# A change to a kernel

A Trainium2 kernel in raw Bass. Each change is traced through the code before it is run; then its result is given, and at the end why.

## The inputs

From the reference program:

~~~python
D_MODEL = 1024
BATCH = 1
SEQ = 256
DEPTH = 2
N_A_LAYERS = DEPTH // 2
N_B_LAYERS = DEPTH - N_A_LAYERS
D_FF = ((8 * D_MODEL // 3) + 127) // 128 * 128
CONV_WIDTH = 31
HEAD_DIM = 128
N_HEADS = D_MODEL // HEAD_DIM
MOBA_BLOCK = 256
MOBA_TOPK = 3
Q_CHUNK = 32
RMS_EPS = 1e-6
LN_EPS = 1e-5
MACARON_WEIGHT = 0.5
NEG_INF = -1e30
GRID_W = 64
NORM_EPS = 1e-6
NA_HEADS = 8
NA_HEAD_DIM = 64
NA_WIDTH = NA_HEADS * NA_HEAD_DIM
NA_KH_MAX = 8
NA_KW = 16
SSD_D_INNER = D_MODEL
SSD_HEAD_DIM = 64
SSD_HEADS = SSD_D_INNER // SSD_HEAD_DIM
SSD_GROUPS = 4
SSD_STATE = 128
SSD_CONV = 4
SSD_CHUNK = 128
SSD_CONV_DIM = SSD_D_INNER + 2 * SSD_GROUPS * SSD_STATE
DT_MIN = 0.001
DT_MAX = 0.1
EVEN_SPLITS = [NA_WIDTH, 2 * NA_WIDTH, 3 * NA_WIDTH,
               3 * NA_WIDTH + SSD_D_INNER,
               3 * NA_WIDTH + SSD_D_INNER + SSD_CONV_DIM]
EVEN_IN_WIDTH = 3 * NA_WIDTH + SSD_D_INNER + SSD_CONV_DIM + 2 * SSD_HEADS
EVEN_MIX_WIDTH = NA_WIDTH + SSD_D_INNER
def setup_inputs(seed=0):
    out = dict(first_inputs(seed))
    for name, value in second_inputs(seed + 1).items():
        if name != "x":
            out[name + "_2"] = value
    return out
def setup_inputs(seed=0):
    import zlib
    import numpy as np
    out = dict(_drawn_inputs(seed))
    spreads = {}
    factors = {'ffn_norm_post': 3.133,
     'kv_norm': 3.862,
     'even_mix_norm_2': 4.556,
     'na_q_norm_2': 8.0,
     'na_k_norm_2': 8.0,
     'na_rel_bias_2': 8.0,
     'ssd_conv_b_2': 8.0,
     'ssd_D_2': 200.0,
     'ssd_out_norm_2': 6.736,
     'odd_mix_norm_2': 8.0,
     'gqa_q_norm_2': 8.0,
     'gqa_k_norm_2': 8.0,
     'ffn_norm_2': 5.234}
    for name, (base, spread) in spreads.items():
        noise = np.random.default_rng([zlib.crc32(name.encode()), seed]).standard_normal(out[name].shape)
        drawn = base * np.exp(spread * noise) if base else spread * noise
        out[name] = __import__('jax').numpy.asarray(drawn.astype(out[name].dtype))
    for name, factor in factors.items():
        out[name] = (out[name] * factor).astype(out[name].dtype)
    return out
~~~

## The kernel

This version passes the check below. Parts that the changes do not touch are left out, as marked.

~~~python
from contextlib import ExitStack
import numpy as np
import concourse.bass as bass
from concourse import mybir
F32 = mybir.dt.float32
F32R = mybir.dt.float32r
ACT = mybir.ActivationFunctionType
ALU = mybir.AluOpType
AX = mybir.AxisListType
D = 1024
FF = 2816
NJ = FF // 256
RAW = 7
HALVED = 4
RING = 5
# ... lines 16 to 83 left out
def pack_stream(i):
# ... lines 85 to 89 left out
    def rows(w, r0):
        out.append(w[r0:r0 + 256].reshape(2, 128, 1024).transpose(1, 0, 2).reshape(128, 2048))
# ... lines 92 to 149 left out
STAGES = ("a", "conv", "b", "c", "attn", "d", "even", "e", "odd", "f")
PIECES = {"a": 33, "conv": 12, "b": 33, "c": 33, "attn": 16, "d": 33, "even": 24, "e": 33, "odd": 10, "f": 33}
FIRST = {s: sum(PIECES[q] for q in STAGES[:n]) for n, s in enumerate(STAGES)}
N_PIECES = sum(PIECES.values())
ENTRY = {"a": "pre00", "conv": "mixpre0", "b": "pre01", "c": "pre10", "attn": "kv", "d": "pre11", "even": "evenmix",
         "e": "ffn0", "odd": "oddmix", "f": "ffn1"}
AFTER = {s: ENTRY[q] for s, q in zip(STAGES, STAGES[1:])}
POST = {"a": "post00", "conv": "mixpost0", "b": "post01", "c": "post10", "attn": "mixpost1", "d": "post11"}
HALF = ("a", "b", "c", "d")
# ... lines 159 to 165 stand in the diff
    return 0 < j < NJ - 2
def pair_bank(j, t):
# ... lines 168 to 176 left out
class Steps:
    def __init__(self, sem):
        self.sem, self.n, self.at = sem, 0, {}
    def __call__(self, *step, by=1):
        self.n += by
        assert self.at.setdefault(step, self.n) == self.n, step
# ... lines 183 to 188 left out
class Waits:
    def __init__(self, engine):
        self.engine, self.seen = engine, {}
    def wait_ge(self, steps, *step):
        if isinstance(self.engine, Silent):
            return
        n = steps.at[step]
        if self.seen.get(steps, 0) < n:
            self.engine.wait_ge(steps.sem, n)
            self.seen[steps] = n
# ... lines 199 to 203 left out
def build(nc, x_in, w_in, rows_in, small_in, cols_in, bias_in, taps_in, rpb_in, cst_in, out):
    ctx = ExitStack()
    with ctx:
        def sb(name, shape, dt=F32, stack=ctx):
            return stack.enter_context(nc.sbuf_tensor(name, shape, dt))
        every = []
        def steps(name):
            every.append(Steps(ctx.enter_context(nc.semaphore("s_" + name))))
            return every[-1]
        ps = ctx.enter_context(nc.psum_tensor("ps", [128, 4096], F32))
        def bank(b, n=1):
            return ps[:, 512 * b:512 * (b + n)]
        sb("gap0", [128, 224])
        with ExitStack() as same:
            raw = sb("raw", [128, RAW, 2048], F32, same)
        wl = sb("wl", [128, RAW, 2048], F32R)
        wh = sb("wh", [128, RING, 2048], F32R)
# ... lines 221 to 333 left out
        with ExitStack() as ph:
            od = Room()
            od.qg = sb("qg", [128, 2, D], F32, ph)
# ... lines 337 to 346 left out
            rooms["odd"] = attention_room("g", ph)
        with ExitStack() as ph:
            rooms["f"] = ffn_room("f", ph)
        hi, lo, lo_pool = steps("hi"), steps("lo"), steps("lo_pool")
# ... lines 351 to 355 left out
        squared, act_hi, silu, hT_hi = steps("squared"), steps("act_hi"), steps("silu"), steps("hT_hi")
        kept, exped, copied = steps("kept"), steps("exped"), steps("copied")
        act_lo, hT_lo, scaled, added, product = steps("act_lo"), steps("hT_lo"), steps("scaled"), steps("added"), steps("product")
        peaked, weighed, convolved, roped, made = steps("peaked"), steps("weighed"), steps("convolved"), steps("roped"), steps("made")
        mean, rstd, pooled = steps("mean"), steps("rstd"), steps("pooled")
        landed = [steps(f"landed{n}") for n in range(RAW)]
# ... lines 362 to 369 left out
        def split_of(p):
            return (lo_pool, p) if (p,) in lo_pool.at else (lo, p)
        def hi_part(p, k):
            return wh[:, p % RING, :].rearrange("p (k n) -> p k n", k=k)
        def lo_part(p, k):
            return wl[:, p % RAW, :].rearrange("p (k n) -> p k n", k=k)
# ... lines 376 to 382 left out
        def M_of(u, r):
            return ev.xc[:, 4 * (u % 2) + 2 * r:4 * (u % 2) + 2 * r + 2, :].rearrange("p c (u n) -> p (c u) n", u=2)
# ... lines 385 to 391 stand in the diff
            return 6 if i == 7 else 7
        def gqa_root(h):
            a = 2 * (h % 8)
            return stat(("r", "qg", h // 8), 16)[:, a:a + 2]
# ... lines 396 to 415 left out
        def spectrum_of(n):
            return n // 2, slice(512 * (n % 2), 512 * (n % 2) + 512)
# ... lines 418 to 420 left out
        class Ring:
            def __init__(self, split):
                self.split, self.next = split, 0
            def room(self, done):
                return self.next < min(done + RING, N_PIECES)
            def fill(self, most, done):
                while most and self.room(done):
                    self.need(self.next + 1)
                    most -= 1
# ... lines 430 to 433 left out
        def tensor_program(pe, on):
            emptied = {}
            def clear(*banks):
                for b in banks:
                    for s in emptied.pop(b, ()):
# ... lines 439 to 449 left out
            def project(name, p, t, b, emptied_by, act=(xTh, xTl), bias=None, mid=None, late=None):
                on.wait_ge(act_lo, name, t, 0)
                clear(b)
                emptied[b] = [emptied_by]
                if bias is not None:
                    mm(bank(b), ones2[:, :], bias, True, False)
                for half in range(2):
                    if p + half < HALVED or p + half in LO_HALVED:
                        on.wait_ge(lo, p + half, "half")
                    else:
                        on.wait_ge(*split_of(p + half))
                    H, L = hi_part(p + half, 4), lo_part(p + half, 4)
                    for k in range(4):
                        kk = 4 * half + k
                        if k == 2 and (p + half < HALVED or p + half in LO_HALVED):
                            on.wait_ge(lo, p + half)
# ... lines 466 to 471 left out
                    if t == 1:
                        m.then_inc(*multiplied(p + half))
                    elif half == 1:
                        m.then_inc(*projected(p))
                    if half == 0 and mid:
                        mid()
            def project_t(name, p, act, b0, emptied_by, mid=None):
                on.wait_ge(act_lo, name, 0, 1)
                on.wait_ge(act_lo, name, 1, 1)
                on.wait_ge(*split_of(p))
                on.wait_ge(*split_of(p + 1))
# ... lines 483 to 500 left out
            def down(stage, p, t, lhs, first, last, emptied_by, mid=None):
                on.wait_ge(*split_of(p))
# ... lines 503 to 531 left out
                def turn(j, ts):
                    b = turn_bank(j, ts[0])
                    clear(b)
                    for t in ts:
                        on.wait_ge(product, f, j, t)
                    for ft in range(2):
                        for t in ts:
                            m = pe.transpose(bank(b)[:, 256 * ft + 128 * t:256 * ft + 128 * t + 128],
                                             r.hb[:, j % 2, t, 128 * ft:128 * ft + 128], ident[:, :])
                    m.then_inc(*turned(f, j, ts[0]))
                    emptied[b] = [(hT_lo, f, j, ts[0])]
# ... lines 543 to 579 left out
            def conv():
# ... lines 581 to 646 left out
                for t in range(2):
                    for q in range(4):
# ... lines 649 to 655 left out
                        on.wait_ge(*split_of(p))
# ... lines 657 to 676 left out
                def scores(i):
                    s = 2 * i
                    clear(s, s + 1)
                    on.wait_ge(copied, "qT", i // 2, i % 2)
                    on.wait_ge(copied, "kT", i // 2, i % 2)
                    for t in range(2):
                        n = 128 * (t + 1)
                        for hh in range(2):
                            h = 2 * i + hh
                            m = mm(bank(s + hh)[:, 256 * t:256 * t + n], at.qT[:, h, 128 * t:128 * t + 128], at.kT[:, h, 0:n], True, True)
                    m.then_inc(*scored("moba", i))
                    emptied[s] = emptied[s + 1] = [(weighed, "moba", i, 1)]
                def turn(i):
                    on.wait_ge(made, "moba", i)
                    for kk in range(2):
                        b = moba_turn(i) + kk
                        clear(b)
                        for hh in range(2):
                            for t in range(kk, 2):
                                m = pe.transpose(bank(b)[:, 256 * hh + 128 * t:256 * hh + 128 * t + 128],
                                                 r.sc[:, i % 3, t, hh, 128 * kk:128 * kk + 128], ident[:, :])
                        m.then_inc(*turned("moba", i, kk))
                        emptied[b] = [(copied, "moba", i, kk)]
# ... lines 700 to 744 left out
            def even():
# ... lines 746 to 834 left out
                def scores(i):
                    clear(6, 7)
                    on.wait_ge(copied, "qk", 1, 1)
                    on.wait_ge(copied, "win")
                    for hh in range(2):
                        mm(bank(6 + hh), ev.trir[:, 0, :], spread(ev.winr[:, :], 1, 8), True, False)
                    for t in range(2):
                        for hh in range(2):
                            u = slice(64 * hh, 64 * hh + 64)
                            m = mm(bank(6 + hh)[:, 256 * t:256 * t + 256], ev.qTn[u, i, 128 * t:128 * t + 128], ev.kTn[u, i, :], False, t == 1)
                    m.then_inc(*scored("hood", i))
                    emptied[6] = emptied[7] = [(weighed, "hood", i, 1)]
                def turn(i, kk):
                    on.wait_ge(made, "hood", i)
                    b = hood_bank(i, kk)
                    clear(b)
                    for hh in range(2):
                        for t in range(2):
                            m = pe.transpose(bank(b)[:, 256 * hh + 128 * t:256 * hh + 128 * t + 128],
                                             hood_P(i)[:, t, hh, 128 * kk:128 * kk + 128], ident[:, :])
                    m.then_inc(*turned("hood", i, kk))
                    emptied[b] = [(copied, "hood", i, kk)]
                def values(i):
                    clear(5)
                    for kk in range(2):
                        on.wait_ge(copied, "hood", i, kk)
                        for hh in range(2):
                            h = 2 * i + hh
                            m = mm(bank(5)[64 * hh:64 * hh + 64, 0:256], ev.vn[:, kk, 64 * h:64 * h + 64], hood_PT(i)[:, kk, hh, :], kk == 0, kk == 1)
                    m.then_inc(*valued("hood", i))
                    emptied[5] = [(act_lo, "ohood", i)]
# ... lines 866 to 881 left out
                emptied[2] = [(copied, "dtT")]
# ... lines 883 to 888 left out
                emptied[3] = [(made, "dt")]
# ... lines 890 to 950 left out
            def odd():
                p0 = FIRST["odd"]
                r = rooms["odd"]
                def kv_part(t):
                    project("oddmix", p0, t, 2 * t, (copied, "vg", t))
                def q_part(t, late=None):
                    project("oddmix", p0 + 2, t, 1 + 2 * t, (roped, "qg", 0, t), late=late)
                def kv_turn(t):
                    on.wait_ge(roped, "kg", t)
                    clear(6 + t)
                    transposes(6 + t, [od.kd[:, t, k, :, :].rearrange("p a d -> p (a d)") for k in range(4)]).then_inc(*flipped("kg", t))
                    emptied[6 + t] = [(copied, "kTg", t)]
                def q_turn(j, t):
                    on.wait_ge(roped, "qg", j, t)
                    b = gqa_turn_bank(j, t)
                    clear(b)
                    transposes(b, [od.qg[:, t, 512 * j + 128 * k:512 * j + 128 * k + 128] for k in range(4)]).then_inc(*flipped("qg", j, t))
# ... lines 968 to 977 stand in the diff
                        m = mm3(bank(t), xTh[:, kk, t, :], xTl[:, kk, t, :], H[:, k, :], L[:, k, :], kk == 0, kk == 7)
                    if t and n % 2:
# ... lines 980 to 982 left out
                def scores(i):
                    on.wait_ge(copied, "kTg", 1)
                    on.wait_ge(copied, "qTg", i // 4, 1)
                    clear(4, 5)
                    for t in range(2):
                        for hh in range(2):
                            u = slice(64 * hh, 64 * hh + 64)
                            m = mm(bank(4 + hh)[:, 256 * t:256 * t + 256], od.qTg[u, i, 128 * t:128 * t + 128], od.kTg[u, i // 2, :], True, True)
                    m.then_inc(*scored("gqa", i))
                    emptied[4], emptied[5] = [(exped, "gqa", i, 0)], [(exped, "gqa", i, 1)]
                def turn(i, kk):
                    on.wait_ge(made, "gqa", i)
                    b = gqa_bank(i, kk)
                    clear(b)
                    for hh in range(2):
                        for t in range(2):
                            m = pe.transpose(bank(b)[:, 256 * hh + 128 * t:256 * hh + 128 * t + 128],
                                             r.sc[:, i % 3, t, hh, 128 * kk:128 * kk + 128], ident[:, :])
                    m.then_inc(*turned("gqa", i, kk))
                    emptied[b] = [(copied, "gqa", i, kk)]
                def values(i):
                    b = gqa_out(i)
                    clear(b)
                    for kk in range(2):
                        on.wait_ge(copied, "gqa", i, kk)
                        for hh in range(2):
                            m = mm(bank(b)[64 * hh:64 * hh + 64, 0:256], od.vg[:, kk, 64 * (i // 2):64 * (i // 2) + 64],
                                   r.PT[:, i % 2, kk, hh, :], kk == 0, kk == 1)
                    m.then_inc(*valued("gqa", i))
                    emptied[b] = [(act_lo, "ogqa", i)]
# ... lines 1013 to 1019 stand in the diff
                    for half in range(2):
                        u = slice(512 * half, 512 * half + 512)
                        m = mm3(bank(2 * t + half), xTh[:, i, t, :], xTl[:, i, t, :], H[:, k, u], L[:, k, u], i == 0, i == 7)
                    if t == 1 and k == 1:
                        m.then_inc(*multiplied(p))
                    elif i == 7:
                        m.then_inc(*tail("odd"))
                    if i == 7:
                        emptied[2 * t] = emptied[2 * t + 1] = [post_step("odd", t)]
# ... lines 1029 to 1056 left out
                turn(2, 0)
                out(0, 0)
                turn(2, 1)
# ... lines 1060 to 1068 stand in the diff
                out(4, 1)
                values(6)
                turn(7, 0)
# ... lines 1072 to 1078 left out
                turn_in(AFTER["odd"], 0)
                out(7, 1)
            on.wait_ge(pooled, "still")
            still = wh[:, RING - 1, :]
# ... lines 1083 to 1095 left out
            odd()
# ... lines 1097 to 1100 left out
        def tmp_free(stage, t):
            before = [q for q in STAGES[:STAGES.index(stage)] if q in POST]
            if t:
                return (squared, AFTER[stage], 0) if AFTER[stage] in LATE else (added, stage, 0)
            return (squared, ENTRY[stage], 1) if ENTRY[stage] in LATE else (added, before[-1], 1)
        def summed(stage, t):
            return (multiplied, FIRST[stage] + PIECES[stage] - 1) if t else (tail, stage)
        def filled(p, t):
            return (multiplied, p + 1) if t else (projected, p)
        def input_free(stage):
            return {"conv": (multiplied, FIRST["conv"] + 11), "attn": (multiplied, FIRST["attn"] + 15),
                    "even": (multiplied, FIRST["even"] + 23), "odd": (multiplied, FIRST["odd"] + 9)}.get(
                stage, (multiplied, ffn_cols(stage, NJ - 1) + 1) if stage in rooms else None)
        def scalar_program(act, on):
            begun = []
            def split_half(p, n):
                u, step = slice(1024 * n, 1024 * n + 1024), (p,) if n else (p, "half")
                on.wait_ge((landed if n else half_landed)[p], p)
                act.activation(wh[:, p, u], raw[:, p, u], ACT.Copy).then_inc(*hi(*step))
                begun.append((p, n))
            def split(p):
                if p < HALVED:
                    for n in range(2):
                        if (p, n) not in begun:
                            split_half(p, n)
                    return
                on.wait_ge(landed[p % RAW], p)
                if p >= RING:
                    on.wait_ge(*used(p - RING))
                act.activation(wh[:, p % RING, :], raw[:, p % RAW, :], ACT.Copy).then_inc(*hi(p))
            ring = Ring(split)
            def norm_stat(name, stage, t):
# ... lines 1133 to 1138 left out
                if name in LATE and t:
                    on.wait_ge(squared, name, 0)
                act.activation(tmp[:, :] if name in LATE else xn[:, t, :], x[:, t, :], ACT.Square, accum_out=stat(("pre", name, t))).then_inc(*squared(name, t))
            def post_stat(stage, t):
# ... lines 1143 to 1145 left out
                act.activation(tmp[:, :], bank(2 * t, 2), ACT.Square, accum_out=stat(("post", stage, t))).then_inc(*squared("post", stage, t))
# ... lines 1147 to 1178 left out
            def ffn(f, free, beside=None):
                r, name, p0 = rooms[f], ENTRY[f], FIRST[f]
                def gate(j, t):
                    on.wait_ge(*filled(ffn_cols(f, j), t))
# ... lines 1183 to 1188 left out
                def turn(j, ts):
                    b = turn_bank(j, ts[0])
                    on.wait_ge(turned, f, j, ts[0])
                    if j >= 2:
                        on.wait_ge(multiplied, ffn_rows(f, j - 2))
                    u = slice(ts[0], ts[-1] + 1)
                    src = bank(b).rearrange("p (f t n) -> p f t n", f=2, t=2)[:, :, u, :]
                    act.activation(r.hTh[:, j % 2, :, u, :], src, ACT.Copy).then_inc(*hT_hi(f, j, ts[0]))
# ... lines 1197 to 1239 left out
            def conv():
                p0 = FIRST["conv"]
                def glu(j, t):
                    on.wait_ge(*filled(p0 + 2 * j, t))
# ... lines 1244 to 1330 left out
            def attn():
                p0 = FIRST["attn"]
                r = rooms["attn"]
                def v_part(j, t):
                    on.wait_ge(*filled(p0 + 2 * j, t))
                    act.activation(at.vv[:, t, 512 * j:512 * j + 512], bank(pair_bank(j, t)), ACT.Copy).then_inc(*copied("vv", j, t))
                def heads(what, p, dst, j, b0, n, scale):
# ... lines 1338 to 1342 left out
                def scores(i):
                    for t in range(2):
                        a = 12 * (i % 3) + 6 * t
                        P = r.sc[:, i % 3, t, :, 0:128 * (t + 1)]
                        on.wait_ge(peaked, "moba", i, t)
                        for hh in range(2):
                            e = act.activation(P[:, hh, :], P[:, hh, :], ACT.Exp, bias=r.sm[:, a + hh:a + hh + 1], accum_out=r.sm[:, a + 2 + hh:a + 3 + hh])
                        e.then_inc(*exped("moba", i, t))
                def turn(i):
                    for kk in range(2):
                        on.wait_ge(turned, "moba", i, kk)
                        if i >= 2:
                            on.wait_ge(valued, "moba", i - 2)
                        act.activation(r.PT[:, i % 2, kk, :, 128 * kk:256], halves(moba_turn(i) + kk, 2)[:, :, 128 * kk:256], ACT.Copy).then_inc(*copied("moba", i, kk))
                def values(i):
                    on.wait_ge(valued, "moba", i)
                    on.wait_ge(*used(p0 + 6))
                    act.activation(xTh[:, 2 * i:2 * i + 2, :, :], bank(moba_out(i)).rearrange("p (h t n) -> p h t n", h=2, t=2), ACT.Copy).then_inc(*act_hi("omoba", i))
# ... lines 1361 to 1409 left out
            def head_stat(dst, src, n, *name):
                act.activation(dst, src.rearrange("p (h d) -> p h d", d=64), ACT.Square).then_inc(*squared(*name))
            def even():
# ... lines 1413 to 1416 left out
                def z_part(j, t):
                    on.wait_ge(*filled(p0 + 2 * j, t))
# ... lines 1419 to 1469 left out
                def qk_stat(j, t):
                    on.wait_ge(*filled(p0 + 12 + 2 * j, t))
# ... lines 1472 to 1492 left out
                def v_part(t):
                    on.wait_ge(*filled(p0 + 16, t))
                    act.activation(ev.vn[:, t, :], bank(6 + t), ACT.Copy).then_inc(*copied("vn", t))
                def group_squares(l):
# ... lines 1497 to 1500 left out
                    a.then_inc(*squared("ssd", l))
# ... lines 1502 to 1506 left out
                def scores(i):
                    P, a = hood_P(i), 12 * (i % 3)
                    for t in range(2):
                        on.wait_ge(peaked, "hood", i, t)
                        for hh in range(2):
                            n = a + 6 * t + hh
                            e = act.activation(P[:, t, hh, :], P[:, t, hh, :], ACT.Exp, bias=ev.sm[:, n:n + 1], accum_out=ev.sm[:, n + 2:n + 3])
                        e.then_inc(*exped("hood", i, t))
                def turn(i, kk):
                    on.wait_ge(turned, "hood", i, kk)
                    if i >= 2:
                        on.wait_ge(valued, "hood", i - 2)
                    else:
                        on.wait_ge(weighed, "ssd", 7)
                        on.wait_ge(formed, "off", 1)
                    act.activation(hood_PT(i)[:, kk, :, :], halves(hood_bank(i, kk), 2), ACT.Copy).then_inc(*copied("hood", i, kk))
                def values(i):
                    on.wait_ge(valued, "hood", i)
                    on.wait_ge(squared, "ssd", 1)
                    act.activation(ev.oTh[:, i, :, :], bank(5)[:, 0:256].rearrange("p (t n) -> p t n", t=2), ACT.Copy).then_inc(*act_hi("ohood", i))
# ... lines 1527 to 1639 left out
            def odd():
                p0 = FIRST["odd"]
                r = rooms["odd"]
                def kv_stat(t):
                    on.wait_ge(*filled(p0, t))
# ... lines 1645 to 1650 left out
                    act.activation(od.kTg[:, :, 128 * t:128 * t + 128], halves(6 + t), ACT.Copy).then_inc(*copied("kTg", t))
                def q_stat(j, t):
                    n = 2 * j + t
                    on.wait_ge(*filled(p0 + 2 + 2 * j, t))
                    if n:
                        on.wait_ge(peaked, "qg", (n - 1) // 2, (n - 1) % 2)
                    head_stat(od.sq[:, :].rearrange("p (h d) -> p h d", d=64), bank((1, 3, 0, 1)[n]), 8, "qg", j, t)
# ... lines 1658 to 1665 stand in the diff
                            on.wait_ge(turned, "gqa", i - 3, 1)
                        for t in range(2):
                            e = act.activation(r.sc[:, i % 3, t, hh, :], bank(4 + hh)[:, 256 * t:256 * t + 256], ACT.Exp,
                                               bias=r.sm[:, a + t:a + t + 1], scale=rr[:, t:t + 1], accum_out=r.sm[:, a + 2 + t:a + 3 + t])
                        e.then_inc(*exped("gqa", i, hh))
                def turn(i, kk):
                    on.wait_ge(turned, "gqa", i, kk)
                    if i >= 2:
                        on.wait_ge(valued, "gqa", i - 2)
                    act.activation(r.PT[:, i % 2, kk, :, :], halves(gqa_bank(i, kk), 2), ACT.Copy).then_inc(*copied("gqa", i, kk))
                def values(i):
                    on.wait_ge(valued, "gqa", i)
                    on.wait_ge(multiplied, p0 + 5)
                    act.activation(xTh[:, i, :, :], bank(gqa_out(i))[:, 0:256].rearrange("p (t n) -> p t n", t=2), ACT.Copy).then_inc(*act_hi("ogqa", i))
# ... lines 1680 to 1685 left out
                q_stat(0, 0)
# ... lines 1687 to 1689 left out
                q_stat(0, 1)
                v_copy(1)
                ring.need(p0 + 6)
                k_copy(0)
                k_copy(1)
                q_turn(0, 0)
                q_turn(0, 1)
                ring.fill(1, p0 + 2)
# ... lines 1698 to 1707 stand in the diff
                values(0)
                turn(1, 1)
                q_turn(1, 1)
                values(1)
                turn(2, 0)
                scores(3)
# ... lines 1714 to 1722 stand in the diff
                turn(7, 0)
                turn(7, 1)
                values(7)
                seam("odd", 0, p0 + 8)
                turn_in(AFTER["odd"], 0, free=(tail, "odd"))
                ring.fill(1, p0 + 9)
                seam("odd", 1, p0 + 10)
# ... lines 1730 to 1739 left out
            ffn("b", (multiplied, FIRST["conv"] + 11))
            ffn("c", input_free("b"))
            attn()
            ffn("d", (multiplied, FIRST["attn"] + 15))
            even()
            ffn("e", (multiplied, FIRST["even"] + 23))
            odd()
            ffn("f", (multiplied, FIRST["odd"] + 9))
        def vector_program(dve, on):
            TT, TS, STT = dve.tensor_tensor, dve.tensor_scalar, dve.scalar_tensor_tensor
            begun = []
            def split_half(p, n):
                u, step = slice(1024 * n, 1024 * n + 1024), (p,) if n else (p, "half")
# ... lines 1753 to 1758 stand in the diff
                        if (p, n) not in begun:
                            split_half(p, n)
                    return
# ... lines 1762 to 1769 stand in the diff
            def pre_scale(name, stage, t, of=None):
                if name not in LATE:
# ... lines 1772 to 1798 left out
            def turn_in(name, t, dst=(xTh, xTl)):
                for b in range(2):
                    on.wait_ge(act_hi, name, t, b)
                    u = slice(4 * b, 4 * b + 4)
                    TT(dst[1][:, u, t, :], halves(6 + b), dst[0][:, u, t, :].bitcast(F32), ALU.subtract).then_inc(*act_lo(name, t, b))
# ... lines 1804 to 1812 left out
            def tables(j):
                if j == 2:
                    on.wait_ge(copied, "dft")
                    TT(cv.dfl[:, :], cv.df[:, :], cv.dfh[:, :].bitcast(F32), ALU.subtract).then_inc(*made("dft"))
                    on.wait_ge(copied, "taps")
                    TT(cv.tl[:, :], cv.taps[:, :], cv.th[:, :].bitcast(F32), ALU.subtract).then_inc(*made("taps"))
                i = j - 2
                if i < 8:
                    row, both = bias_row_of(i), cv.bhl[0:2, 512 * i:512 * i + 512]
                    on.wait_ge(copied, "bias", i)
                    TT(row, row, both.bitcast(F32), ALU.subtract).then_inc(*made("bias_lo", i))
# ... lines 1824 to 1827 left out
            def ffn(f, beside=None):
                r, name, p0 = rooms[f], ENTRY[f], FIRST[f]
# ... lines 1830 to 1832 left out
                def turn(j, ts):
                    u = slice(ts[0], ts[-1] + 1)
                    src = bank(turn_bank(j, ts[0])).rearrange("p (f t n) -> p f t n", f=2, t=2)[:, :, u, :]
                    on.wait_ge(hT_hi, f, j, ts[0])
                    TT(r.hTl[:, j % 2, :, u, :], src, r.hTh[:, j % 2, :, u, :].bitcast(F32), ALU.subtract).then_inc(*hT_lo(f, j, ts[0]))
# ... lines 1838 to 1841 left out
                def gather(j):
                    on.wait_ge(hT_hi, f, j, 0)
                    TT(by_quarters(r.hTl, j), came(r, j), by_quarters(r.hTh, j).bitcast(F32), ALU.subtract).then_inc(*hT_lo(f, j, 0))
# ... lines 1845 to 1858 left out
                for j in range(2, NJ - 1):
                    p = ffn_cols(f, j)
# ... lines 1861 to 1891 left out
            def conv():
# ... lines 1893 to 1897 left out
                def u_lo(j, t):
                    on.wait_ge(act_hi, "u", j, t)
                    TT(cv.ul[:, j % 2, t, :], cv.u[:, j % 2, t, :], cv.uh[:, j % 2, t, :].bitcast(F32), ALU.subtract).then_inc(*act_lo("u", j, t))
# ... lines 1901 to 1916 left out
                def y_lo(j, w):
                    on.wait_ge(act_hi, "y", j, w)
                    TT(cv.yl[:, w, :, :], cv.y[:, w, :, :], cv.yh[:, w, :, :].bitcast(F32), ALU.subtract).then_inc(*act_lo("y", j, w))
# ... lines 1920 to 1927 left out
                def normal(t):
                    on.wait_ge(made, "mv", t)
                    on.wait_ge(rstd, "ln", t)
                    for b in range(2):
                        u = cv.ya[:, t, 512 * b:512 * b + 512]
                        TS(u, u, stat(("mv", t), 2)[:, 0:1], stat(("r", "ln", t)), ALU.subtract, ALU.mult).then_inc(*kept("ya", t, b))
                def begin(t, b):
# ... lines 1935 to 1937 left out
                    TT(xTl[:, v, t, :], u, xTh[:, v, t, :].bitcast(F32), ALU.subtract).then_inc(*act_lo("convout", t, b))
# ... lines 1939 to 2003 left out
            def attn():
# ... lines 2005 to 2030 left out
                def values(i):
                    on.wait_ge(act_hi, "omoba", i)
                    d = slice(2 * i, 2 * i + 2)
                    TT(xTl[:, d, :, :], bank(moba_out(i)).rearrange("p (h t n) -> p h t n", h=2, t=2), xTh[:, d, :, :].bitcast(F32), ALU.subtract).then_inc(*act_lo("omoba", i))
# ... lines 2035 to 2071 left out
            def head_sum(dst, n, *name):
                on.wait_ge(squared, *name)
# ... lines 2074 to 2077 left out
            def even():
# ... lines 2079 to 2084 left out
                def heads(ap):
# ... lines 2086 to 2103 left out
                def steps_middle():
# ... lines 2105 to 2107 left out
                    STT(d[5], d[3], -1.0, d[2], ALU.add, ALU.subtract).then_inc(*made("off"))
# ... lines 2109 to 2111 left out
                def steps_end():
                    on.wait_ge(made, "off_by")
                    on.wait_ge(copied, "ln")
                    TT(d[4], d[4], d[5], ALU.subtract).then_inc(*made("log"))
                    on.wait_ge(made, "log")
                    STT(d[0], d[0], 0.0, d[4], ALU.max, ALU.add).then_inc(*made("step"))
                    on.wait_ge(made, "step")
# ... lines 2119 to 2162 left out
                def entering(l):
                    on.wait_ge(copied, "xs", 1 - l, 1)
                    on.wait_ge(made, "dte")
                    TT(xe_of(l).rearrange("p (h d) -> p h d", d=64), heads(xn[:, 1 - l, :]), spread(ev.dte[:, l, :], 2, 64), ALU.mult).then_inc(*made("xe", l))
# ... lines 2167 to 2173 left out
                def crossed(l):
# ... lines 2175 to 2177 left out
                    TT(heads(tmp[:, :]), heads(bank(0, 2)), spread(ev.dec[:, 1 - l, :], 2, 64), ALU.mult).then_inc(*product("off", l))
                def skipped(l):
                    Dk = small[:, SMALL["dskip"][0]:SMALL["dskip"][0] + 16]
                    on.wait_ge(copied, "xs", l, 1)
                    if l:
                        on.wait_ge(made, "ssd_sum", 0)
                    TT(heads(ev.sk[:, :]), heads(xn[:, l, :]), spread(Dk, 2, 64), ALU.mult).then_inc(*made("xk", l))
                    on.wait_ge(made, "xk", l)
                    on.wait_ge(product, "off", l)
                    TT(ev.sk[:, :], ev.sk[:, :], tmp[:, :], ALU.add).then_inc(*made("ssd_skip", l))
# ... lines 2188 to 2205 left out
                def turn_ssd(l):
                    for b in range(2):
                        on.wait_ge(act_hi, "ssd", l, b)
                        u = slice(4 * b, 4 * b + 4)
                        TT(xTl[:, u, l, :], halves((2 if l else 6) + b), xTh[:, u, l, :].bitcast(F32), ALU.subtract).then_inc(*act_lo("ssd", l, b))
# ... lines 2211 to 2238 left out
                def values(i):
                    on.wait_ge(act_hi, "ohood", i)
                    TT(ev.oTl[:, i, :, :], bank(5)[:, 0:256].rearrange("p (t n) -> p t n", t=2), ev.oTh[:, i, :, :].bitcast(F32), ALU.subtract).then_inc(*act_lo("ohood", i))
# ... lines 2242 to 2244 left out
                TT(ev.wdl[:, :, :], wd, ev.wdh[:, :, :].bitcast(F32), ALU.subtract).then_inc(*made("wd"))
# ... lines 2246 to 2296 left out
                skipped(0)
                gated(0)
                weigh(4)
                ring.fill(1, p0 + 16)
# ... lines 2301 to 2313 stand in the diff
                normed(1)
                divide(1)
                scores(2)
                turn_ssd(1)
# ... lines 2318 to 2326 stand in the diff
                values(2)
                values(3)
                ring.fill(1, p0 + 21)
# ... lines 2330 to 2334 left out
            def odd():
                p0 = FIRST["odd"]
                r = rooms["odd"]
# ... lines 2338 to 2349 left out
                def rope(m, src, n, t, dst, *name):
# ... lines 2351 to 2353 left out
                    if before:
                        on.wait_ge(roped, *before[-1])
                    before.append(name)
# ... lines 2357 to 2361 left out
                    v.then_inc(*roped(*name))
# ... lines 2363 to 2365 left out
                def k_rope(t):
                    dst = od.kg[:, t, :].rearrange("p (h d) -> p h d", d=64)
                    head_scale(dst, bank(2 * t)[:, 0:256], 4, "kg", t)
                    on.wait_ge(made, "kg", t)
# ... lines 2370 to 2376 stand in the diff
                    head_sum(od.sq[:, :].rearrange("p (h d) -> p h d", d=64), 8, "qg", j, t)
                def scores(i):
                    on.wait_ge(scored, "gqa", i)
                    for hh in range(2):
                        a = 12 * (i % 3) + 6 * hh
                        dve.tensor_reduce(r.sm[:, a:a + 2], bank(4 + hh).rearrange("p (t n) -> p t n", t=2), AX.X, ALU.max, negate=True).then_inc(*made("peak", i, hh))
                        on.wait_ge(rstd, "qg", i // 4, 1)
                        on.wait_ge(made, "peak", i, hh)
                        TT(r.sm[:, a:a + 2], r.sm[:, a:a + 2], gqa_root(2 * i + hh), ALU.mult).then_inc(*peaked("gqa", i, hh))
# ... lines 2386 to 2395 left out
                def values(i):
                    on.wait_ge(act_hi, "ogqa", i)
                    TT(xTl[:, i, :, :], bank(gqa_out(i))[:, 0:256].rearrange("p (t n) -> p t n", t=2), xTh[:, i, :, :].bitcast(F32), ALU.subtract).then_inc(*act_lo("ogqa", i))
# ... lines 2399 to 2404 left out
                q_rope(0, 0)
                k_part(1)
                q_sum(0, 0)
                ring.fill(1, p0)
                k_rope(1)
                q_rope(0, 1)
# ... lines 2411 to 2424 stand in the diff
                scores(3)
                ring.fill(1, p0 + 3)
                values(1)
# ... lines 2428 to 2436 left out
                seam("odd", 0, p0 + 8)
                turn_in(AFTER["odd"], 0)
                ring.fill(1, p0 + 9)
                seam("odd", 1, p0 + 10)
# ... lines 2441 to 2456 left out
            odd()
            ffn("f")
        def gpsimd_program(pool, on):
# ... lines 2460 to 2465 left out
            def pre_root(name, t):
                on.wait_ge(squared, name, t)
                root((name, t), stat(("pre", name, t)), 1.0 / D, 1e-6)
            def post_root(stage, t):
                m = 4.0 if stage in HALF else 1.0
                on.wait_ge(squared, "post", stage, t)
# ... lines 2472 to 2483 left out
            def even():
# ... lines 2485 to 2491 left out
                def group_root(l):
                    on.wait_ge(squared, "ssd", l)
# ... lines 2494 to 2501 left out
            def odd():
                def head_root(name, n):
                    on.wait_ge(peaked, *name)
                    mul, add = (1.0 / 64, 1e-6) if name[0] == "kg" else (1.0, 64e-6)
                    to = None if name[0] == "kg" else stat(("r", "qg", name[1]), 16).rearrange("p (h t) -> p t h", t=2)[:, name[2], :]
# ... lines 2507 to 2509 left out
                head_root(("qg", 0, 0), 8)
                head_root(("qg", 0, 1), 8)
                head_root(("qg", 1, 0), 8)
                head_root(("qg", 1, 1), 8)
                seam("odd")
            pool.memset(mhalf[:, :], -0.5).then_inc(*pooled("mhalf"))
            pool.memset(wh[:, RING - 1, 0:640].bitcast(F32), 0.0).then_inc(*pooled("still"))
# ... lines 2517 to 2529 left out
        def sync_program(sp, on):
# ... lines 2531 to 2541 left out
            def fetch(upto):
                for p in range(loaded[0], upto):
                    if p in moves:
                        move(*moves.pop(p))
                    if p >= RAW:
                        on.wait_ge(*used(p - RAW))
                    if p < HALVED:
                        sp.dma_start(raw[:, p, 0:1024], w_in[p, :, 0:1024]).then_inc(*half_landed[p](p, by=16))
                        sp.dma_start(raw[:, p, 1024:2048], w_in[p, :, 1024:2048]).then_inc(*landed[p](p, by=16))
                    else:
                        sp.dma_start(raw[:, p % RAW, :], w_in[p]).then_inc(*landed[p % RAW](p, by=16))
# ... lines 2553 to 2561 left out
            def constant(dst, name, n, step):
                a = CST[name][0]
                sp.dma_start(dst, cst_in[:, a:a + n]).then_inc(*const_in[step](by=16))
# ... lines 2565 to 2588 left out
            on.wait_ge(squared, "pre00", 1)
# ... lines 2590 to 2643 left out
        for program, engine in programs:
# ... lines 2645 to 2666 left out
~~~

## The check

Each version is built for the chip and then run in the instruction-level simulator with its race detector on. The run must end, and the outputs must be finite and agree with the reference within bounds. A version can fail by a data race, a semaphore race, a deadlock, NaN or inf, wrong values, a read of memory that it has not written, or a refusal by the build. The simulator fills memory that was never written with NaN and refuses most reads of bytes that still belong to an earlier tile.

## Change 1, to the kernel above

~~~diff
--- before.py
+++ after.py
@@ -159,7 +159,7 @@
 LATE = {ENTRY[s] for s in "abcdef"}
 def ffn_cols(f, j):
     return FIRST[f] + (3 * j - 1 if j else 0)
-LO_HALVED = [ffn_cols(f, 1) + 1 for f in "cd"]
+LO_HALVED = [ffn_cols(f, 1) + 1 for f in "cd"] + [FIRST["odd"] + 5, FIRST["odd"] + 6]
 def ffn_rows(f, j):
     return FIRST[f] + (3 * j + 4 if j < NJ - 1 else 32)
 def carried(j):
@@ -385,7 +385,7 @@
         def xe_of(l):
             return ev.xc[:, 12 - 4 * l:16 - 4 * l, :].rearrange("p c n -> p (c n)")
         def gqa_turn_bank(j, t):
-            return 2 + t if j else 6 + t
+            return 2 + t if j else 4 + t
         def gqa_bank(i, kk):
             return 4 + kk if i == 7 else 6
         def gqa_out(i):
@@ -968,10 +968,10 @@
                     emptied[b] = [(copied, "qTg", j, t)]
                 def q_quarter(t, n):
                     p = p0 + 4 + n // 2
-                    on.wait_ge(*split_of(p))
+                    on.wait_ge(lo, p, *(("half",) if n == 2 else ()))
                     if n == 0:
                         clear(t)
-                        emptied[t] = [(roped, "qg", 1, t)]
+                        emptied[t] = [(roped, "qg", 1, t), (squared, "qg", 1, t)]
                     H, L = hi_part(p, 4), lo_part(p, 4)
                     for k in range(2 * (n % 2), 2 * (n % 2) + 2):
                         kk = 4 * (n // 2) + k
@@ -1013,7 +1013,7 @@
                 def out(i, t):
                     p, k = p0 + 6 + i // 2, i % 2
                     on.wait_ge(act_lo, "ogqa", i)
-                    on.wait_ge(*split_of(p))
+                    on.wait_ge(lo, p, *(("half",) if i == 0 else ()))
                     if i == 0:
                         clear(2 * t, 2 * t + 1)
                     H, L = hi_part(p, 2), lo_part(p, 2)
@@ -1060,9 +1060,9 @@
                 out(0, 1)
                 for i in range(3, 7):
                     scores(i + 1)
+                    values(i - 1)
                     if i > 3:
                         out(i - 3, 1)
-                    values(i - 1)
                     turn(i, 0)
                     out(i - 2, 0)
                     turn(i, 1)
@@ -1658,8 +1658,8 @@
                 def q_turn(j, t):
                     on.wait_ge(flipped, "qg", j, t)
                     act.activation(od.qTg[:, 4 * j:4 * j + 4, 128 * t:128 * t + 128], halves(gqa_turn_bank(j, t)), ACT.Copy).then_inc(*copied("qTg", j, t))
-                def scores(i):
-                    for hh in range(2):
+                def scores(i, heads=(0, 1)):
+                    for hh in heads:
                         a, rr = 12 * (i % 3) + 6 * hh, gqa_root(2 * i + hh)
                         on.wait_ge(peaked, "gqa", i, hh)
                         if i >= 3:
@@ -1698,10 +1698,10 @@
                 scores(0)
                 q_stat(1, 0)
                 ring.fill(1, p0 + 3)
+                turn(0, 0)
                 scores(1)
-                turn(0, 0)
+                turn(0, 1)
                 q_stat(1, 1)
-                turn(0, 1)
                 turn(1, 0)
                 scores(2)
                 q_turn(1, 0)
@@ -1714,9 +1714,15 @@
                 for i in range(3, 7):
                     turn(i - 1, 1)
                     ring.fill(1, p0 + i + 1)
-                    scores(i + 1)
-                    values(i - 1)
-                    turn(i, 0)
+                    if i == 3:
+                        scores(i + 1, (0,))
+                        turn(i, 0)
+                        scores(i + 1, (1,))
+                        values(i - 1)
+                    else:
+                        scores(i + 1)
+                        values(i - 1)
+                        turn(i, 0)
                 turn(6, 1)
                 ring.fill(1, p0 + 8)
                 values(6)
@@ -1753,6 +1759,11 @@
                 on.wait_ge(hi, *step)
                 TT(wl[:, p, u], raw[:, p, u], wh[:, p, u].bitcast(F32), ALU.subtract).then_inc(*lo(*step))
                 begun.append((p, n))
+            def lo_half(p, n):
+                u, step = slice(1024 * n, 1024 * n + 1024), (p,) if n else (p, "half")
+                on.wait_ge(hi, p)
+                TT(wl[:, p % RAW, u], raw[:, p % RAW, u], wh[:, p % RING, u].bitcast(F32), ALU.subtract).then_inc(*lo(*step))
+                begun.append((p, n))
             def split(p):
                 if p < HALVED:
                     for n in range(2):
@@ -1762,8 +1773,8 @@
                 on.wait_ge(hi, p)
                 if p in LO_HALVED:
                     for n in range(2):
-                        u, step = slice(1024 * n, 1024 * n + 1024), (p,) if n else (p, "half")
-                        TT(wl[:, p % RAW, u], raw[:, p % RAW, u], wh[:, p % RING, u].bitcast(F32), ALU.subtract).then_inc(*lo(*step))
+                        if (p, n) not in begun:
+                            lo_half(p, n)
                     return
                 TT(wl[:, p % RAW, :], raw[:, p % RAW, :], wh[:, p % RING, :].bitcast(F32), ALU.subtract).then_inc(*lo(p))
             ring = Ring(split)
@@ -2301,13 +2312,13 @@
                 weigh(5)
                 crossed(1)
                 normed(0)
+                skipped(1)
                 weigh(6)
                 turn_ssd(0)
                 weigh(7)
                 ring.fill(1, p0 + 17)
                 ring.need(p0 + 22)
                 scores(0)
-                skipped(1)
                 gated(1)
                 divide(0)
                 scores(1)
@@ -2318,9 +2329,9 @@
                 divide(2)
                 ring.fill(1, p0 + 18)
                 values(0)
-                ring.fill(1, p0 + 19)
                 scores(3)
                 values(1)
+                ring.fill(1, p0 + 19)
                 divide(3)
                 ring.fill(1, p0 + 20)
                 ring.need(p0 + 24)
@@ -2370,7 +2381,10 @@
                     rope(1, dst, 4, t, [od.kd[:, t, :, 0, :], od.kd[:, t, :, 1, :]], "kg", t)
                 def q_rope(j, t):
                     b = (1, 3, 0, 1)[2 * j + t]
-                    on.wait_ge(squared, "qg", j, t)
+                    if j:
+                        on.wait_ge(*filled(p0 + 4, t))
+                    else:
+                        on.wait_ge(squared, "qg", j, t)
                     rope(0, bank(b).rearrange("p (h d) -> p h d", d=64), 8, t,
                          [od.qg[:, t, 512 * j:512 * j + 512].rearrange("p (h d) -> p h d", d=64)], "qg", j, t)
                 def q_sum(j, t):
@@ -2411,14 +2425,15 @@
                 ring.need(p0 + 6)
                 q_sum(0, 1)
                 scores(0)
-                ring.fill(1, p0 + 2)
+                q_rope(1, 0)
                 scale(0)
                 scores(1)
-                q_rope(1, 0)
                 q_sum(1, 0)
+                lo_half(p0 + 6, 0)
                 scale(1)
                 scores(2)
                 q_rope(1, 1)
+                ring.fill(1, p0 + 2)
                 scale(2)
                 values(0)
                 q_sum(1, 1)
~~~

### Trace

1. The diff, in order.
- `LO_HALVED` gains `FIRST["odd"] + 5` and `+ 6`. `FIRST["odd"]` = 33+12+33+33+16+33+24+33 = 217, so pieces 222 and 223. Semaphore `lo`, buffer `wl`.
- `gqa_turn_bank(0, t)`: banks 6, 7 become 4, 5.
- PE `q_quarter`: waits on `lo` directly, `"half"` for n == 2; `emptied[t]` gains `(squared, "qg", 1, t)`.
- PE `out`: waits on `lo` directly, `"half"` for i == 0.
- PE loop: `values(i - 1)` moves ahead of `out(i - 3, 1)`; banks `gqa_out`, 2, 3.
- ScalarE `scores` takes `heads`; `turn(0, 0)`, `turn(0, 1)` move earlier; trip i == 3 is split per head. Semaphores `exped`, `copied`.
- VectorE `lo_half` becomes a function with `begun`.
- VectorE `even`: `skipped(1)` and `ring.fill(1, p0 + 19)` move.
- VectorE `q_rope(1, t)` waits on `filled(p0 + 4, t)` in place of `(squared, "qg", 1, t)`; PSUM banks 0 and 1.
- VectorE `odd` order: `q_rope(1, 0)` earlier, `lo_half(p0 + 6, 0)` added, `ring.fill(1, p0 + 2)` later.

2. Are the new `lo` steps defined and do they cover the reads? `q_quarter` has p = 221 for n = 0, 1 and p = 222 for n = 2, 3. For n == 2, k runs over 0, 1, so `L[:, k, :]` with `lo_part(p, 4)` is columns 0:1024, which `lo_half(222, 0)` writes before `lo(222, "half")`. For n == 3, k = 2, 3 is columns 1024:2048 and the wait is `(lo, 222)`, raised by `lo_half(222, 1)`. In `out`, i == 0 gives p = 223, k = 0 of `lo_part(p, 2)`, columns 0:1024, covered by `lo(223, "half")`; i == 1 reads 1024:2048 after `(lo, 223)`. Pieces 224 to 226 wait on the full step. Whether any of 221 to 226 is split under `lo_pool` lies in lines left out.

3. The early `lo_half(223, 0)`. It writes `wl[:, 6, 0:1024]` (223 % 7 = 6) and reads `wh[:, 3, ...]` (223 % 5 = 3) after `on.wait_ge(hi, p)`. ScalarE's `split(223)` waits `landed[6]` and `used(218)`, and comes from `ring.fill(1, p0 + 2)`, which stands before ScalarE's `scores(0)`, so no cycle forms. The later VectorE `ring.fill(1, p0 + 2)` calls `split(223)`, finds `(223, 0)` in `begun`, and issues only n = 1. Each half is written once.

4. Banks 4, 5 for the first q transposes. PE `q_turn` does `clear(b)` and sets `emptied[b] = [(copied, "qTg", j, t)]`. PE `scores(0)` waits `(copied, "qTg", 0, 1)` and does `clear(4, 5)`, so the ScalarE copies out of banks 4 and 5 finish before the score matmuls write them. ScalarE's `q_turn` uses the same function and waits `flipped`. That pair is closed by `clear(4, 5)`; the earlier users of 4 and 5 are in left-out lines.

5. PE loop reorder, i = 3 to 6. `values(i - 1)` does `clear(7)`, waiting `(act_lo, "ogqa", i - 2)`, then `(copied, "gqa", i - 1, kk)`. ScalarE issues `turn(i - 1, 1)` at the head of trip i and `values(i - 2)` in the trip before, neither behind ScalarE `scores(i + 1)`. `out(i - 3, 1)` carries its own `act_lo` wait. Bank 7 and banks 2, 3 differ.

6. ScalarE trip i == 3: `scores(4, (0,))`, `turn(3, 0)`, `scores(4, (1,))`, `values(2)`. `turn(3, 0)` waits `(turned, "gqa", 3, 0)`; PE `turn(3, 0)` needs `(made, "gqa", 3)` and `(copied, "gqa", 2, 1)`, both from earlier work. PE `scores(5)` waits `exped(4, 1)` and comes after PE `turn(3, 1)`. ScalarE `values(2)` now follows `turn(3, 0)`; the `act_lo("ogqa", 2)` that VectorE `values(2)` raises after it is first needed by PE `values(3)` in trip 4. Whether VectorE's `values(2)` stands ahead of `made("gqa", 3)` is in left-out lines; the printed `values(1)` after `scores(3)` puts it later. The earlier `turn(0, 0)`, `turn(0, 1)` keep their `turned` waits.

7. VectorE `even`. `skipped(1)` now directly follows `crossed(1)`, `normed(0)`. It waits `(copied, "xs", 1, 1)`, `(made, "ssd_sum", 0)` and `(product, "off", 1)`; `crossed(1)` and `gated(0)` are issued before it. The writer of `ssd_sum` is left out. The moved fill only delays one piece by two calls.

8. `q_rope(1, t)`: which accesses meet in the bank? `b = (1, 3, 0, 1)[2 * j + t]` gives bank 0 for t = 0 and bank 1 for t = 1. The writer is PE `q_quarter`, `mm3(bank(t), ...)`, ending in `filled(221, t)`.
- ScalarE `q_stat(1, t)`: `on.wait_ge(*filled(p0 + 2 + 2 * j, t))` = `filled(221, t)`, then `(peaked, "qg", ...)` of the previous pair, then `Square` reading `bank((1, 3, 0, 1)[n])`, the same bank, all 128 partitions, raising `squared("qg", 1, t)`.
- VectorE `q_rope(1, t)`: now `filled(221, t)` only, then `rope(0, bank(b)...)` reads the same bank.
Before the change the `squared` wait put the VectorE reads after the ScalarE read.

9. Does another printed wait order them for t = 0? VectorE order: `q_sum(0, 1)`, `scores(0)`, `q_rope(1, 0)`. Its waits are `squared("qg", 0, 1)`, `scored`, `rstd`, `made`, `projected`, `roped`; none follows `squared("qg", 1, 0)`, which is first waited in `q_sum(1, 0)`, later. ScalarE order: `scores(0)`, `q_stat(1, 0)`. It waits `(peaked, "gqa", 0, hh)` from VectorE `scores(0)`, which precedes `q_rope(1, 0)`; nothing waits on `roped("qg", 1, 0)`. Both engines are released by `projected(221)` and by the end of VectorE `scores(0)`, so both read bank 0 with no order between them.

10. For t = 1: VectorE `scores(2)`, `q_rope(1, 1)`; ScalarE `scores(1)`, `turn(0, 1)`, `q_stat(1, 1)`. PE `scores(2)` does `clear(4, 5)` on `exped("gqa", 1, hh)`, which ScalarE raises before `q_stat(1, 1)`, not after. Bank 1 is open in the same way.

11. Is read against read a fault? The Trainium skill, "PSUM — Partial Sum Buffer", states that two engines on one bank and quadrant at once raise a collision error, a ScalarE read with a VectorE read included, and that colliding readers mostly get wrong data. The added `(squared, "qg", 1, t)` in `emptied[t]` only holds the PE's next write to banks 0, 1; it does not separate the two readers.

12. Weighing. Steps 2 to 7 close on printed lines or end in left-out lines, with no deadlock shown. Steps 8 to 11 give an unordered ScalarE and VectorE pair on PSUM bank 0, then bank 1, present on every schedule as a missing order. The forecast is a bank conflict at `q_rope(1, 0)` against `q_stat(1, 0)`, reported as a data race; a pass remains possible only if the detector lets two reads of one bank go by.

Verdict before the run: it fails with a data race (chance of passing: 30 in 100).

### Result

The version failed with a data race.

~~~text
PsumBankConflict: PSUM bank conflict (core 0): Activation READ(ps) and the earlier DVE READ(ps) both use PSUM bank 0, partitions 0-31, and nothing orders them: the earlier instruction is DVE instruction #907 and engine Activation is only synchronized with DVE instructions through #905.
Prior Instruction I-11933 : DVE TensorTensor out=[dt.float32@r1_set:[[512, 128], [1, 512]]] in=[dt.float32@ps_set:[[4096, 128], [1, 512]], dt.float32@gcs_set:[[512, 128], [0, 8], [1, 64]]] op=AluOpType.mult  update:S[s_made]++1
Current Instruction I-9838 : ACT Activation wait:S[s_projected]>=77 out=[dt.float32@qsq_set:[[512, 128], [1, 512]]] in=[dt.float32@ps_set:[[4096, 128], [1, 512]], 0, 1, 0] func=ActivationFunctionType.Square  update:S[s_squared]++1
~~~

## Trying a fix

Steps 8 to 10 found this fault: DVE #907 is a multiply of `q_rope(1, t)` on PSUM bank 0, and the Activation Square is `q_stat(1, 0)`, synchronized through #905. The repair must order both readers, for both `t`; restoring `squared` does so within the new schedule.

~~~diff
--- before.py
+++ after.py
@@ -2382,8 +2382,5 @@
                 def q_rope(j, t):
                     b = (1, 3, 0, 1)[2 * j + t]
-                    if j:
-                        on.wait_ge(*filled(p0 + 4, t))
-                    else:
-                        on.wait_ge(squared, "qg", j, t)
+                    on.wait_ge(squared, "qg", j, t)
                     rope(0, bank(b).rearrange("p (h d) -> p h d", d=64), 8, t,
                          [od.qg[:, t, 512 * j:512 * j + 512].rearrange("p (h d) -> p h d", d=64)], "qg", j, t)
~~~

`squared("qg", 1, t)` follows the ScalarE read and the matmuls it waited for, so banks 0 and 1 each get one reader at a time. `q_stat(1, 0)` needs only earlier VectorE work; `q_stat(1, 1)` also follows `turn(0, 1)`, which needs `scale(0)`, already issued. A cycle is therefore unlikely. The main risk is a fault in the reordered loops or in left-out lines that the first message hid. Chance of passing: 82 in 100.

The patched version passed the check.

The pass confirms that the restored `squared` wait clears the conflict and that this order does not deadlock; the patched version was not run on a chip. The patch cures the fault for both `t`. It gives up the change's earlier release of `q_rope(1, t)`. "Needs only earlier VectorE work" is false: `q_stat(1, 0)` also waits for the PE's `filled(p0 + 4, 0)`. The weighing of a cycle guessed at left-out PE lines.

## Why change 1 failed

The rule comes from the message and from the Trainium skill, "PSUM — Partial Sum Buffer": two engines may not use one bank and quadrant at once, read against read included. In the passing kernel `on.wait_ge(squared, "qg", j, t)` kept the two readers apart. A chip would be harmed when the reads overlap: the page reports a collision error and wrong data read.

The trace in hindsight. Steps 8, 9 and 11 decided it and named the pair in the message. Step 5's "`values(i - 2)` in the trip before" fails for i = 3, where ScalarE's `values(1)` stands ahead of the loop. Step 9's "nothing waits on `roped("qg", 1, 0)`" is too wide: the PE's `q_turn(1, 0)` waits for it, but no printed ScalarE wait ahead of `q_stat(1, 0)` does, so its conclusion stands. Steps 2, 4, 6 and 7 rested on left-out lines. The result settles step 12's doubt: the detector refuses unordered reads of one bank and quadrant by two engines. Step 10's bank 1 conflict is not in the message, which names only bank 0, and the PE order around `scores(2)` that it depends on is left out; the patched version orders that pair with the same `squared` wait.

To carry over. When a wait between ScalarE and VectorE is replaced by a wait on the producer, check whether both engines read the same PSUM bank and quadrant. Two readers still need an order between them, and a wait that holds only the PE's next write does not give it.
